# A change to a kernel

A Trainium2 kernel in Tile. Each change is traced through the code before it is run; then its result is given, and at the end why.

## The inputs

From the reference program:

~~~python
D_MODEL = 1024
BATCH = 1
SEQ = 512
DEPTH = 2
HEAD_DIM = 64
ROPE_THETA = 10000.0
NORM_EPS = 1e-6
BLOCK = 128
A_HEADS = 6
IDX_HEADS = 8
IDX_DIM = 64
TOPK_MAX = 256
B_GROUPS = ((128, 1), (512, 4), (2048, 16))
B_HEADS_PER_GROUP = 4
B_HEADS = B_HEADS_PER_GROUP * len(B_GROUPS)
C_HEADS = 8
C_KV_HEADS = 2
C_WINDOW = 128
N_BRANCHES = 3
D_FF = 4 * D_MODEL
IN_WIDTHS = (A_HEADS * HEAD_DIM, HEAD_DIM, HEAD_DIM,
             IDX_HEADS * IDX_DIM, IDX_DIM, IDX_HEADS,
             B_HEADS * HEAD_DIM, B_HEADS * HEAD_DIM, B_HEADS * HEAD_DIM,
             C_HEADS * HEAD_DIM, C_KV_HEADS * HEAD_DIM, C_KV_HEADS * HEAD_DIM,
             N_BRANCHES * D_MODEL)
IN_WIDTH = sum(IN_WIDTHS)
SB_HEADS = 4
MLA_HEADS = 4
RWKV_HEADS = 8
SB_WIDTH = SB_HEADS * HEAD_DIM
MLA_WIDTH = MLA_HEADS * HEAD_DIM
RWKV_WIDTH = RWKV_HEADS * HEAD_DIM
MIX_WIDTH = SB_WIDTH + MLA_WIDTH + RWKV_WIDTH
MLA_Q_LORA = 192
MLA_KV_LORA = 128
MLA_NOPE_DIM = 64
MLA_ROPE_DIM = 32
def setup_inputs(seed=0):
    out = dict(first_inputs(seed))
    for name, value in second_inputs(seed + 1).items():
        if name != "x":
            out[name + "_2"] = value
    return out
def setup_inputs(seed=0):
    import zlib
    import numpy as np
    out = dict(_drawn_inputs(seed))
    spreads = {}
    factors = {'idx_k_norm': 3.262,
     'sinks': 8.0,
     'mla_q_norm_2': 8.0,
     'mla_kv_norm_2': 8.0,
     'rwkv_w2_2': 3.809,
     'rwkv_a0_2': 6.695,
     'rwkv_gn_g_2': 8.0,
     'rwkv_gn_b_2': 8.0,
     'ffn_conv_b_2': 8.0}
    for name, (base, spread) in spreads.items():
        noise = np.random.default_rng([zlib.crc32(name.encode()), seed]).standard_normal(out[name].shape)
        drawn = base * np.exp(spread * noise) if base else spread * noise
        out[name] = __import__('jax').numpy.asarray(drawn.astype(out[name].dtype))
    for name, factor in factors.items():
        out[name] = (out[name] * factor).astype(out[name].dtype)
    return out
~~~

## The kernel

This version passes the check below. Parts that the changes do not touch are left out, as marked.

~~~python
import numpy as np
from contextlib import ExitStack
import concourse.bass as bass
import concourse.tile as tile
from concourse import mybir
F32 = mybir.dt.float32
F32R = mybir.dt.float32r
I32 = mybir.dt.int32
AF = mybir.ActivationFunctionType
OP = mybir.AluOpType
AX = mybir.AxisListType
S = 512
D = 1024
NT = S // 128
# ... lines 15 to 90 left out
    at = {"wa": rw + 1536 + N, "gd": rw + 1664 + N, "m0": 768 + N, "m2": 960 + N,
          "m1": np.concatenate([896 + np.arange(64), 1088 + np.arange(32), np.full(32, -1)])}
# ... lines 93 to 111 left out
        self.at, self.parts, self.n = {}, [], 0
    def add(self, name, v):
        v = np.asarray(v, np.float32).reshape(-1, 128)
        self.at[name] = (self.n, v.shape[0])
# ... lines 116 to 152 left out
def layout(ins):
# ... lines 154 to 193 left out
    ct = np.cos(ang).astype(f)
# ... lines 195 to 210 left out
class Clock:
# ... lines 212 to 220 left out
    def keys(ap):
        ap = plain(ap)
        pitch = max(ap.ap[0][0], 1)
        lo = ap.offset % pitch
        hi = lo
        for st, n in list(ap.ap)[1:]:
            d = st * (n - 1)
            lo, hi = lo + min(d, 0), hi + max(d, 0)
        return [(ap.tensor.name, q) for q in range(max(lo * 4 // pitch, 0), min(hi * 4 // pitch, 3) + 1)]
    def ready(self, ap):
        return max(self.w.get(n, (0.0, None))[0] for n in self.keys(ap))
    def done(self, ap):
        return max(x.get((ap.tensor.name, q), (0.0, None))[0] for q in range(4) for x in (self.w, self.r))
# ... lines 234 to 265 left out
        two = op in ("tensor_scalar", "tensor_copy") and not psum
# ... lines 267 to 273 left out
        more = self.TO_PE if e == "tensor" else 0.0
        ki, ko = [n for x in ins for n in self.keys(x)], [n for x in outs for n in self.keys(x)]
        for n, at in [(n, self.w) for n in ki + ko] + [(n, self.r) for n in ko]:
# ... lines 277 to 296 left out
class Flow:
# ... lines 298 to 301 left out
    def keep(self, n):
        self.kept += n - self.cur.kept
        self.cur.kept = n
# ... lines 305 to 307 left out
    def urgent(self, gen):
        self.urgents.append(Task(gen))
# ... lines 310 to 345 left out
    def until(self, cond, when=None):
        ck = self.clock
        while True:
# ... lines 349 to 354 left out
            if cond():
                nxt.append(when())
# ... lines 357 to 359 left out
class Stream:
    LOADS, PARTS, AHEAD, EXTRA = 4, 3, 3, 1
    def __init__(self, K, tiles):
        self.K, self.tiles = K, tiles
# ... lines 364 to 373 left out
    def splitter(self):
        K = self.K
        nc, ck = K.nc, K.clock
        while self.ns < len(self.tiles):
# ... lines 378 to 385 left out
            t = self.st.pop(self.ns)
            while ck.ready(t) > K.flow.now:
                yield "at", ck.ready(t)
            if own:
# ... lines 390 to 393 left out
                self.ring.append(self.ns)
# ... lines 395 to 397 left out
            for H, L, x in parts:
                nc.scalar.activation(H, x, AF.Copy)
# ... lines 400 to 402 left out
            self.parts[self.ns] = [(H, L) for H, L, _ in parts]
# ... lines 404 to 406 left out
            if sums and sums[0] is not None:
                scr = K.ch(name="scr", shape=(128, 2, 128))
                for k in range(4):
                    nc.scalar.activation(scr, t.rearrange("p (o k c) -> p k o c", o=2, k=4)[:, k], AF.Copy,
# ... lines 411 to 414 left out
    def next(self):
        if self.k == 8:
            self.K.flow.until(lambda: self.nu in self.parts,
                              lambda: max(self.K.clock.ready(p[1]) for p in self.parts[self.nu]))
            self.cur = self.parts.pop(self.nu)
# ... lines 420 to 423 left out
        s = slice(i * 128, (i + 1) * 128)
# ... lines 425 to 432 left out
class Held(list):
    def __init__(self, ws, n):
        self.ws, self.n = ws, n
    def __getitem__(self, k):
        while len(self) <= k:
            self.append(self.ws.next())
            self.last = self.ws.nu - 1
        return list.__getitem__(self, k)
HALF = slice(0, 256), slice(256, 512)
ROT = [(i + 16) % 32 for i in range(32)]
class Chunk:
    def __init__(self, ap, slot, arena):
        self.ap, self.slot, self.arena = ap, slot, arena
        self.tensor = ap.tensor
        arena.clock.start_at(ap, arena.since[slot])
    def __del__(self):
        self.arena.since[self.slot] = self.arena.clock.done(self.ap)
        self.arena.free.append(self.slot)
# ... lines 451 to 454 left out
    def rearrange(self, *a, **k):
        return self.ap.rearrange(*a, **k)
def slot(xs, i):
    return lambda v: xs.__setitem__(i, v)
def full(xs):
    return all(x is not None for x in xs)
def plain(x):
    return x.ap if isinstance(x, Chunk) else x
class Arena:
# ... lines 464 to 470 left out
    def take(self, shape, dt, name):
        slot = min(self.free, key=lambda i: self.since[i])
        self.free.remove(slot)
        return Chunk(self.pool.tile(list(shape), dt, name=name, tag=f"{self.name}{slot}", bufs=1), slot, self)
# ... lines 475 to 490 left out
class Kern:
    SPARE = 14
    NX = 3
    RK = 0, 0, 0, 0, 0
# ... lines 495 to 500 stand in the diff
    EX = 3, 3, 4
    def __init__(self, tc, A, at, out, dbg=None, stop=None):
        self.clock = Clock()
        self.tc, self.nc, self.A, self.at, self.out = tc, Engines(tc.nc, self.clock), A, at, out
        self.dbg, self.stop = dbg or {}, stop
        self.flow = Flow(self.clock)
        self.label = None
    def ch(self, dt=F32, name="c", shape=(128, 512)):
        f = self.flow
        if f.cur is not None and f.cur.kept:
            f.keep(f.cur.kept - 1)
        return self.free.take(shape, dt, name)
    def need(self, n):
        f = self.flow
        while f.cur.kept < n:
            if len(self.free) - f.kept >= n - f.cur.kept:
                f.keep(n)
            else:
                yield None
    def room(self, n):
        self.flow.until(lambda: len(self.free) - self.flow.kept >= n)
    def bank(self, shape=(128, 512)):
# ... lines 523 to 526 left out
    def take(self, shape=(128, 512)):
        while len(self.pfree) < 2 or self.pfree.when() > self.flow.now + 0.3:
            yield None
        return self._bank(shape)
    def sm(self, n, name, bufs=4, dt=F32):
        return self.sp.tile([128, n], dt, name=name, tag=f"s{n}_{name}", bufs=bufs)
# ... lines 533 to 546 left out
    def split(self, x, scale=None):
        nc = self.nc
        H, L = self.ch(F32R, "h"), self.ch(F32R, "l")
        if scale is None:
            nc.scalar.activation(H, x, AF.Copy)
# ... lines 552 to 556 left out
    def split_g(self, x, put, scale=None):
# ... lines 558 to 560 left out
        if scale is None:
            nc.scalar.activation(H, x, AF.Copy)
# ... lines 563 to 568 left out
        put((H, L))
        yield 0.6
    def block(self, xs, w=None, half=None, pt=None):
        nc, flow = self.nc, self.flow
# ... lines 573 to 575 left out
        c = slice(0, S) if half is None else HALF[half]
# ... lines 577 to 591 left out
    def pair(self, xs):
        nc, flow = self.nc, self.flow
        ws = [self.ws.hold(8) for _ in range(2)]
        pts = [self.bank() for _ in range(2)]
# ... lines 596 to 608 left out
    def blocks_n(self, xs, halves, n):
        if not halves:
            for _ in range(n):
# ... lines 612 to 615 left out
        for i in range(n):
            ws.append(self.ws.hold(8))
            pts.append(self.block(xs, ws[i], 0))
        while pts:
            w = ws.pop(0)
            yield self.block(xs, w, 1, pts.pop(0))
# ... lines 622 to 626 left out
    def norm_chunk(self, x, j, first=False):
# ... lines 628 to 631 left out
        yield from self.split_g(x, slot(xs, j), self.col(self.ngain, j))
# ... lines 633 to 642 left out
    def col_sums(self, ps, lhs, rhs, n):
        for i in range(NT):
            self.nc.tensor.matmul(ps[:, i, :n], lhs[:, i * 128:(i + 1) * 128], rhs, start=True, stop=True)
    def bcast(self, nat):
# ... lines 647 to 668 left out
        ps = yield from self.take((128, 4, 1))
# ... lines 670 to 684 left out
    def setup(self, es):
# ... lines 686 to 690 left out
        self.sp = es.enter_context(tc.tile_pool(name="sp", bufs=2))
# ... lines 692 to 719 left out
        self.ident, self.ones = cst[:, :128], cst[:, 128:]
# ... lines 721 to 729 left out
    def rope_tables(self):
# ... lines 731 to 742 left out
        c2 = float(np.float32(np.floor((2 * np.pi - c1) * 2 ** 20) / 2 ** 20))
# ... lines 744 to 760 left out
    def rope_g(self, pt, T, put, scale=None):
# ... lines 762 to 785 left out
    def transposed(self, x):
        pt = yield from self.take((128, 4, 128))
        for i in range(NT):
            self.nc.tensor.transpose(pt[:, i, :], x[:, i * 128:(i + 1) * 128], self.ident)
        yield 0.5
        return pt
    def values_g(self, pt, put, n=128):
# ... lines 793 to 801 left out
        tr = yield from self.transposed(x)
# ... lines 803 to 841 left out
        ps = []
# ... lines 843 to 870 left out
        on = self.ch(name="on")
# ... lines 872 to 886 left out
        pt = yield from self.take((128, 4, 128))
# ... lines 888 to 901 left out
    def workers(self, jobs, n, rank=1):
        q = list(jobs)
        def work():
            while q:
                yield from q.pop(0)
                self.flow.keep(0)
        for _ in range(n):
            self.flow.add(work(), rank)
# ... lines 910 to 977 left out
    def jobs_a(self, aq, K, masks, OT, done):
        jobs = []
# ... lines 980 to 989 left out
    def jobs_c(self, cq, B, M, nsnk, snk, l, OT, done):
        jobs = []
# ... lines 992 to 1005 left out
    def dilated_values(self, pt, g, put):
# ... lines 1007 to 1011 left out
        nc.vector.tensor_tensor(x, pt, self.rstdB, op=OP.mult)
        del pt
        yield 0.6
        tr = yield from self.take((128, 4, 128))
# ... lines 1016 to 1028 left out
        runs = [(0, (0, 1)), (1, (2, 3))] if g == 0 else [(0, (0, 1, 2, 3))]
# ... lines 1030 to 1055 left out
        for s, at in sc:
# ... lines 1057 to 1083 left out
        for p, at in pts:
# ... lines 1085 to 1107 left out
    def dilated_out(self, B, OT, done):
# ... lines 1109 to 1113 left out
        ps = yield from self.take((128, 4, 128))
# ... lines 1115 to 1121 left out
        ps = yield from self.take((128, 4, 16))
# ... lines 1123 to 1125 left out
        nat = self.sp.tile([128, 4, 2, 2, 4], F32, name="dnat", bufs=1)
# ... lines 1127 to 1147 left out
        ps = yield from self.take((128, 4, 128))
# ... lines 1149 to 1154 left out
        ps = yield from self.take((128, 4, 8))
# ... lines 1156 to 1197 left out
        nc.scalar.activation(x, pt, AF.Identity, bias=0.0, scale=self.col(f"idx{l}"))
# ... lines 1199 to 1236 left out
    def first_layer(self, l):
        nc, A, flow = self.nc, self.A, self.flow
# ... lines 1239 to 1251 left out
        two = self.pair(xs) if l == 0 else [self.block(xs)]
# ... lines 1253 to 1269 left out
        def b_part(sp):
            for g in range(3):
                for n in "qkv":
                    self.room(4)
                    pt = self.block(xs)
                    put = lambda t, n=n, g=g: Bd.__setitem__((n, sp, g), t)
# ... lines 1276 to 1308 left out
        def branch(b, OT, done, ndone):
            gs = [None] * 8
            for j in range(8):
# ... lines 1312 to 1316 left out
                if b < 2:
                    flow.urgent(gated_g(self.block(OT), gs, j, b))
            if b == 2:
                flow.until(lambda: len(done) == ndone)
                OT = self.all_parts(OT)
                for j in range(8):
                    flow.urgent(gated_g(self.block(OT), gs, j, b))
        b_part(0)
        cq, B = [None] * 4, {}
        for j in range(4):
            self.room(8)
            flow.urgent(self.rope_g(self.block(xs), T, slot(cq, j)))
        flow.urgent(self.rope_g(self.block(xs), T, lambda t, B=B: B.__setitem__("ck", t)))
        flow.urgent(self.values_g(self.block(xs), lambda t, B=B: B.__setitem__("vc", t)))
        nc.vector.tensor_scalar(nsnk, snk, -1.0, None, op0=OP.mult)
        OTc, dc = [], []
        self.workers(self.jobs_c(cq, B, M, nsnk, snk, l, OTc, dc), 2)
# ... lines 1334 to 1353 left out
        for j in range(8):
            flow.urgent(res_g(self.block(m), j, f"h{l}a"))
        del m, gated_g
        xs = self.nxs
        flow.urgent(self.norm_rstd(square=True))
        acc = [None] * 8
        def up_g(pt, put):
# ... lines 1361 to 1367 left out
            yield from self.split_g(r, put)
        def acc_g(pt, j):
            yield from self.need(1)
            a = self.ch(name="pacc")
            nc.scalar.activation(a, pt, AF.Copy)
# ... lines 1373 to 1384 left out
        for half in range(2):
            hid = [None] * 16
            for f in range(16):
                flow.urgent(up_g(self.block(xs), slot(hid, f)))
# ... lines 1389 to 1392 left out
            for j in range(8):
                pt = self.block(hid)
                flow.urgent(acc_g(pt, j) if half == 0 else down_g(pt, j))
# ... lines 1396 to 1402 left out
    def between(self):
        nc, A, flow = self.nc, self.A, self.flow
        self.xs = self.nxs
        flow.urgent(self.norm_rstd())
        self.two = self.kp.tile([128, 2], F32, name="two")
# ... lines 1408 to 1420 left out
    def scaled(self, pt, p=slice(0, 128), scale=1.0):
# ... lines 1422 to 1427 left out
    def spill(self):
# ... lines 1429 to 1432 left out
        while x:
# ... lines 1434 to 1436 left out
            self.side.dma_start(self.xd[8 - len(x)], x.pop(0))
    def fill(self):
        self.x = []
        for j in range(8):
            x = self.ch(name="x")
            self.side.dma_start(x, self.xd[j])
            self.x.append(x)
# ... lines 1444 to 1447 left out
    def shifted_g(self, pt, mu, put, norm):
        nc = self.nc
        if norm:
            c = yield from self.scaled(pt)
            del pt
            yield 0.6
            yield from self.need(1)
            p = self.ch(name="tp")
        else:
            yield from self.need(2)
            c, p = self.ch(name="tc"), self.ch(name="tp")
            nc.scalar.activation(c, pt, AF.Copy)
            del pt
            yield 0.5
        nc.scalar.activation(p[:, :1], c[:, :1], AF.Copy, scale=-1.0)
        nc.gpsimd.tensor_tensor(p[:, 1:], c[:, :S - 1], c[:, 1:], op=OP.subtract)
        yield 1.2
        yield 0.6
# ... lines 1466 to 1471 stand in the diff
        self.xs = None
        R = {"k": [None] * 4, "r": [None] * 4, "v": [None] * 4}
        lora = [self.ch(name="lora") for _ in range(2)]
# ... lines 1475 to 1478 left out
        mu = lambda i: self.col(f"mu{l}", i)
# ... lines 1480 to 1489 left out
        flow.add(self.rwkv_prep(l, R), self.RK[0])
        flow.add(self.rwkv_inverse(R), self.RK[1])
        for _ in range(2):
            flow.add(self.rwkv_pairs(R), self.RK[2])
        flow.add(self.rwkv_state(l, R), self.RK[3])
        flow.add(self.rwkv_out(l, R, OTr, dr), self.RK[4])
        four = self.blocks_n(xs, l > 0, self.NA[0])
        for i, n in enumerate(ORDER):
            pt = next(four) if i < self.NA[0] else self.block(xs)
            j = int(n[1]) if n[1].isdigit() else 0
            if n[0] == "m":
                flow.urgent(self.mla_block(l, pt, j, mc))
            elif n[0] == "s":
                flow.urgent(self.sb_block(pt, j, sbx, l == 0))
            elif n == "wa":
                flow.urgent(self.shifted_g(pt, mu(0), put_wa, l == 0))
# ... lines 1506 to 1512 stand in the diff
                    pass
            if n == self.MLA:
# ... lines 1515 to 1518 left out
        self.sb(l, sbx, OTs, ds, lambda: len(dm) == NT and "KR" in R)
        del sbx, mc
        flow.until(lambda: len(dm) == len(ds) == NT)
# ... lines 1522 to 1533 left out
        def rest_g(pt, j, h):
# ... lines 1535 to 1540 left out
            while h not in ln["pm"]:
                yield None
            nc.vector.tensor_tensor(x[:, c], x[:, c], ln["pm"][h][:, :256], op=OP.subtract)
# ... lines 1544 to 1556 left out
            if ln["c"][h] == 8:
                del ln["pm"][h]
            yield 0.4
        def mean_g(h, o):
            while "wB" not in R:
# ... lines 1562 to 1568 left out
                nc.vector.tensor_scalar(wB, w[:, 4, :, None].to_broadcast([128, 4, 128]), 1.0 / D, None, op0=OP.mult)
# ... lines 1570 to 1573 left out
            pm = yield from self.take()
            for m in range(4):
                nc.tensor.matmul(pm[:, :256], R["wB"][:, m, :], o[m][:, c], start=(m == 0), stop=False)
            while not all(first):
                yield None
            nc.tensor.matmul(pm[:, :256], self.mean, self.lacc[:, c], start=False, stop=True)
            self.ln["pm"][h] = pm
            del pm
            yield 0.5
        for j in range(8):
            flow.urgent(part_g(self.block(o), j))
# ... lines 1585 to 1588 left out
        for h in range(2):
            flow.until(lambda: len(dr) >= 2 * h + 2)
            if h == 0:
                self.room(8)
                o = [(self.ch(F32R, "h"), self.ch(F32R, "l"), [False, False]) for _ in range(4)]
            for m in range(4):
                self.split_half(OTr[m], o[m], h)
            flow.urgent(mean_g(h, list(OTr)))
# ... lines 1597 to 1600 left out
            for j in range(8):
                if h == 0:
                    ws.append(self.ws.hold(4))
                flow.urgent(rest_g(self.block(o, ws[j], h), j, h))
# ... lines 1605 to 1607 left out
            flow.urgent(self.lnorm_g(h))
        del o, ws, OTr, OTs, OTm, R
        def act_g(pt, f, put):
# ... lines 1611 to 1620 left out
            put(c)
            yield 0.5
        def gate_g(pt, c, put):
            while not c:
                yield None
            t = c.pop()
# ... lines 1627 to 1629 left out
            yield from self.split_g(t, put)
# ... lines 1631 to 1633 left out
        for f in range(22):
            c = []
            flow.urgent(act_g(next(four) if f < self.NA[1] // 2 else self.block(xs), f, c.append))
            flow.urgent(gate_g(next(four) if f < self.NA[1] // 2 else self.block(xs), c, slot(hid, f)))
            if f == self.NA[1] // 2 - 1:
                for _ in four:
# ... lines 1640 to 1642 left out
        def res_g(pt, j, h=None):
            c = slice(0, S) if h is None else HALF[h]
# ... lines 1645 to 1651 left out
        for j in range(6):
            flow.urgent(res_g(self.block(hid), j))
        self.ws.extra = self.EX[2]
        w = {}
        for h in range(2):
            for j in (6, 7):
                if h == 0:
                    w[j] = self.ws.hold(22)
                flow.urgent(res_g(self.block(hid, w[j], h), j, h))
# ... lines 1661 to 1672 left out
    def lsum(self, j, h):
        nc, ln = self.nc, self.ln
        hs = (0, 1) if h is None else (h,)
        if h is None and (ln["n"][0] > 0) == (ln["n"][1] > 0):
            hs = (None,)
# ... lines 1678 to 1691 left out
    def center_g(self, h):
# ... lines 1693 to 1696 left out
        pm = yield from self.take()
# ... lines 1698 to 1724 left out
        ps = yield from self.take((128, 2, 1))
# ... lines 1726 to 1779 left out
    def mla_block(self, l, pt, a, mc):
        nc = self.nc
        p = slice(0, 64 if a == 1 else 128)
# ... lines 1783 to 1790 left out
        if a == 1:
            kr = mc["kr"] = self.ch(name="kr")
            nc.scalar.activation(kr[64:96], pt[64:96], AF.Copy)
        mc["sq", a], mc["cg", a] = sq, cg
        yield 1.0
    def mla(self, l, mc, OT, done):
        nc, A, flow = self.nc, self.A, self.flow
        T, Q, K, V = {}, {}, {}, []
# ... lines 1799 to 1803 left out
        def prep():
# ... lines 1805 to 1813 left out
            for i in range(NT):
                t = slice(i * 128, (i + 1) * 128)
# ... lines 1816 to 1827 left out
            q = [self.ch(name="mq") for _ in range(4)]
            for m in range(3):
# ... lines 1830 to 1833 left out
                if m < 2:
                    nc.scalar.activation(q[2 * m][:64], pt[:64], AF.Copy)
                    nc.scalar.activation(q[2 * m + 1][:64], pt[64:], AF.Copy)
                    del pt
                    yield 1.0
                else:
                    ro = []
                    yield from self.rope_g(pt, T, ro.append)
                    del pt
                    yield 0.1
                    for h in range(4):
                        nc.scalar.activation(q[h][64:96], ro[0][32 * h:32 * h + 32], AF.Copy)
# ... lines 1846 to 1851 left out
            nc.scalar.activation(rB, pb, AF.Copy)
            del pb, uqA, uqB, ro, q
            yield 0.5
            k = [self.ch(name="mk") for _ in range(4)]
# ... lines 1856 to 1864 left out
            r = slice(64, 96)
# ... lines 1866 to 1875 left out
            for a in range(2):
# ... lines 1877 to 1882 left out
                nc.vector.tensor_tensor(v, pt, rs[:, 1, 2 * a:2 * a + 2, None].to_broadcast([128, 2, 256]), op=OP.mult)
                del pt
                V.append(v)
                yield 0.6
        del C, Sn
        flow.urgent(prep())
        jobs = []
        for i in range(NT):
            def make(h, i=i):
                n = (i + 1) * 128
# ... lines 1893 to 1899 stand in the diff
            t = yield from self.scaled(pt, scale=0.125 if n < 2 else 1.0)
            yield from self.need(1)
        else:
            yield from self.need(2)
            t = self.ch(name="sbx")
            nc.scalar.activation(t, pt, AF.Copy, scale=0.125 if n < 2 else 1.0)
        del pt
        yield 0.5
        if n >= 4:
            yield 0.1
            tr = yield from self.transposed(t)
            t = self.ch(name="sbv", shape=(128, 4, 128))
            nc.scalar.activation(t, tr, AF.Copy)
            del tr
            yield 0.5
        qkv[n // 2][n % 2] = t
    def sb(self, l, qkv, OT, done, gate):
        q, k, v = qkv
        past = self.const(512, 256)
# ... lines 1919 to 1925 stand in the diff
        n = (i + 1) * 128
        dg = slice(n - 128, n)
        def job(h):
# ... lines 1929 to 1931 left out
                yield None
            if st["o"] is None:
# ... lines 1934 to 1940 stand in the diff
            w, kp = self.ch(name="w"), self.ch(name="kp")
            nc.scalar.activation(kp[:, :n], ps[:, :n], AF.Sigmoid, scale=-1.0)
# ... lines 1943 to 1948 left out
            nc.vector.tensor_tensor_scan(cum[:, n - 2::-1], kp[:, n - 1:0:-1], self.zeros(n - 1), 1.0,
                                         op0=OP.mult, op1=OP.add)
# ... lines 1951 to 1956 stand in the diff
                nc.tensor.transpose(pt[:, a * 128:(a + 1) * 128], w[:, a * 128:(a + 1) * 128], self.ident)
            yield n / 1200.0
            yield from self.need(1)
            p = self.ch(name="pT")
            nc.scalar.activation(p[:, :n], pt[:, :n], AF.Copy)
# ... lines 1962 to 1970 left out
            if st["n"] == 4:
                yield from self.out_tile(st, 4, OT, i)
                done.append(i)
        return [job(h) for h in range(4)]
    def rwkv_prep(self, l, R):
        nc = self.nc
        K = INV_SQRT_E_HALF
# ... lines 1978 to 1987 left out
        def decay(j):
            yield from self.need(5)
            lora, wa = R["lora"], R["wa"]
            cj = slice(j * 128, (j + 1) * 128)
            pw = yield from self.take()
            nc.tensor.matmul(pw, lora[0][:64, cj], wa[:64], start=True, stop=True)
            yield 0.9
            u, cs = self.ch(name="u"), self.ch(name="cs")
            nc.scalar.activation(u, pw, AF.Tanh, bias=hw[:, j:j + 1], scale=0.5)
            del pw
            yield 0.5
            nc.vector.tensor_scalar(u, u, 1.0, None, op0=OP.add)
            for c in range(NT):
                t = slice(c * 128, (c + 1) * 128)
                nc.vector.tensor_tensor_scan(cs[:, t], u[:, t], self.zeros(128), 0.0, op0=OP.add, op1=OP.add)
            pa = yield from self.take()
            nc.tensor.matmul(pa, lora[0][64:, cj], wa[64:], start=True, stop=True)
            yield 0.9
            a = ag[j] = self.ch(name="a")
            nc.scalar.activation(a, pa, AF.Tanh, bias=ha[:, j:j + 1], scale=0.5)
            del pa, lora, wa
            bm = self.sp.tile([128, 2, 4], F32, name="bm", bufs=4)
            nc.vector.tensor_scalar(bm[:, 0], cs[:, 63::128], K, None, op0=OP.mult)
            nc.vector.tensor_scalar(bm[:, 1], cs[:, 63::128], -K, None, op0=OP.mult)
            yield 0.5
            E2, E3 = self.ch(name="E2"), self.ch(name="E3")
            nc.vector.tensor_scalar(a, a, 0.5, 0.5, op0=OP.mult, op1=OP.add)
            for c in range(NT):
                t = slice(c * 128, (c + 1) * 128)
                nc.scalar.activation(E2[:, t], cs[:, t], AF.Exp, bias=bm[:, 0, c:c + 1], scale=-K)
                nc.scalar.activation(E3[:, t], cs[:, t], AF.Exp, bias=bm[:, 1, c:c + 1], scale=K)
                if c == 1:
                    yield 0.6
            nc.scalar.activation(ep[:, j], bm[:, 0], AF.Exp)
            nc.scalar.activation(em[:, j], bm[:, 1], AF.Exp)
            e2[j], e3[j] = E2, E3
# ... lines 2024 to 2030 stand in the diff
                yield None
            yield from self.need(1)
            if pn is None:
                pn = yield from self.take((128, 4, 8))
# ... lines 2035 to 2037 left out
            self.col_sums(pn[:, :, 2 * j:2 * j + 2], q, self.two, 2)
            yield 1.0
        n2 = self.sp.tile([128, 4, 8], F32, name="n2", bufs=2)
        nc.vector.tensor_scalar(n2, pn, 1e-12, None, op0=OP.max)
        del pn, q
# ... lines 2043 to 2045 left out
        for i in range(NT):
            nc.tensor.transpose(pr[:8, i * 128:(i + 1) * 128], rn[:, i, :], self.ident)
# ... lines 2048 to 2051 left out
        nc.scalar.activation(rT[:8], pr[:8], AF.Copy)
# ... lines 2053 to 2055 left out
        R.pop("wa")
        R["lora"][0] = None
        f = self.sp.tile([128, 4, 4], F32, name="fdec", bufs=2)
        for j in range(4):
            nc.vector.tensor_tensor(f[:, j, :3], e2[j][:, 127:511:128], em[:, j, 1:], op=OP.mult)
# ... lines 2061 to 2075 stand in the diff
            R["k"][j] = R["r"][j] = ag[j] = None
            kk, t = self.ch(name="kk"), self.ch(name="t")
            nc.vector.tensor_scalar(t, a, -1.0, self.col(f"k_a{l}", j), op0=OP.add, op1=OP.mult)
            yield 0.9
            nc.vector.scalar_tensor_tensor(kk, k, self.col(f"k_k{l}", j), rb, op0=OP.mult, op1=OP.mult)
            del rb
            nc.vector.scalar_tensor_tensor(k, t, 1.0, k, op0=OP.add, op1=OP.mult)
            yield 1.0
            nc.gpsimd.tensor_tensor(a, kk, a, op=OP.mult)
            nc.vector.scalar_tensor_tensor(t, r, self.col(f"r_k{l}", j), k, op0=OP.mult, op1=OP.mult)
            E2, E3 = e2[j], e3[j]
            e2[j] = e3[j] = None
            for c2 in range(2):
                s = slice(c2 * 256, c2 * 256 + 256)
                KR[j][c2] = self.ch(name="KR", shape=(128, 2, 2, 128))
                kv, ev = kk[:, s].rearrange("p (c t) -> p c t", c=2), E2[:, s].rearrange("p (c t) -> p c t", c=2)
                nc.vector.tensor_tensor(KR[j][c2][:, :, 0, 1:], kv[:, :, 1:], ev[:, :, :127], op=OP.mult)
# ... lines 2093 to 2100 stand in the diff
                s = slice(c2 * 256, c2 * 256 + 256)
                nc.vector.tensor_tensor(KR[j][c2][:, :, 1, :], r[:, s].rearrange("p (c t) -> p c t", c=2),
# ... lines 2103 to 2119 stand in the diff
        Dm = [self.ch(name="D", shape=(128, 16, 32)) for _ in range(2)]
        def gather(c, g):
            for qd in range(4):
                p = slice(32 * qd, 32 * qd + 32)
                for hf in range(2):
                    a0 = 32 * qd + 16 * hf
                    u0 = 8 * c + 4 * g
                    nc.scalar.activation(Dm[hf][p, :, u0:u0 + 4].rearrange("p t u -> p u t"),
                                         AT[c][g][p, :, a0:a0 + 16], AF.Copy)
                if qd == 1:
                    yield 0.6
        last = None
        for c in range(NT):
# ... lines 2133 to 2139 stand in the diff
                nc.vector.tensor_tensor(t, ps, msk[:, None, :128].to_broadcast([128, 4, 128]), op=OP.mult)
                del ps, t
# ... lines 2142 to 2147 left out
        Du = [self.ch(name="Du", shape=(128, 16, 32)) for _ in range(2)]
        X = [self.ch(name="X", shape=(128, 16, 32)) for _ in range(2)]
# ... lines 2150 to 2156 left out
        tmp = [self.ch(name="tmp") for _ in range(2)]
        for jc in range(31):
# ... lines 2159 to 2161 left out
            for hf in range(2):
# ... lines 2163 to 2167 left out
                nc.vector.tensor_tensor(tv, Du[hf][:, lo:, jc:jc + 1].to_broadcast([128, m, w]),
                                        row[:, None, :].to_broadcast([128, m, w]), op=OP.mult)
                todo.append((X[hf][:, lo:, :w], tv))
# ... lines 2171 to 2179 left out
        def expand(c, g):
# ... lines 2181 to 2184 left out
            for qd in range(4):
                p = slice(32 * qd, 32 * qd + 32)
                for hf in range(2):
                    a0 = 32 * qd + 16 * hf
                    u0 = 8 * c + 4 * g
                    nc.scalar.activation(tt[p, :, a0:a0 + 16],
                                         Du[hf][p, :, u0:u0 + 4].rearrange("p t u -> p u t"), AF.Copy)
# ... lines 2192 to 2194 left out
            for lev in range(2):
                px = yield from self.take((128, 4, 128))
                for j in range(4):
                    nc.tensor.transpose(px[:, j, :], tt[:, j, :], self.ident)
                yield from self.need(2)
                xn, ab = self.ch(name="xn", shape=(128, 4, 128)), self.ch(name="ab", shape=(128, 4, 128))
                nc.gpsimd.tensor_tensor(ab, AT[c][g].ap, low[:, None, lev * 128:lev * 128 + 128]
                                        .to_broadcast([128, 4, 128]), op=OP.mult)
                yield 0.5
                nc.scalar.activation(xn, px, AF.Copy)
                del px
# ... lines 2206 to 2211 left out
                nc.scalar.activation(un, pu, AF.Copy)
# ... lines 2213 to 2223 left out
        self.workers([expand(c, g) for c in range(NT) for g in range(2)], self.NX, self.RK[1])
    def rwkv_pairs(self, R):
        nc = self.nc
        bf = [slice(0, 64), slice(64, 128)]
        while "Du" not in R or not full(R["v"]):
            yield None
        while R.setdefault("pc", 0) < NT:
            c = R["pc"]
# ... lines 2232 to 2272 stand in the diff
        Ms = None
        while "KR" not in R:
# ... lines 2275 to 2277 left out
        KR = R["KR"]
        for c in range(NT):
# ... lines 2280 to 2286 stand in the diff
                if c:
                    nc.tensor.matmul(px[:, 2 * j:2 * j + 2, :], KR[j][c // 2][:, c % 2, 0, :], Ms[:, j, :],
# ... lines 2289 to 2295 stand in the diff
            xn = self.ch(name="xn", shape=(128, 8, 64))
            nc.scalar.activation(xn, px, AF.Copy, scale=-1.0)
            del px
            yield 0.5
            pS = yield from self.take()
            for h in range(8):
                nc.tensor.matmul(pS[:, hs[h]], R["TT", c, h % 2][:, h // 2, :], xn[:, h, :], start=True, stop=True)
            yield 1.7
            yield from self.need(1)
            sa = self.ch(name="sa")
            nc.scalar.activation(sa, pS, AF.Copy)
            del pS, xn
            yield 0.5
            if c + 1 < NT:
                pm = yield from self.take((128, 4, 128))
# ... lines 2311 to 2317 stand in the diff
                if c:
                    nc.tensor.matmul(py[:, 2 * j:2 * j + 2, :], KR[j][c // 2][:, c % 2, 1, :], Ms[:, j, :],
# ... lines 2320 to 2328 stand in the diff
                yield from self.need(3)
                fb, Mn = self.ch(name="fb", shape=(128, 4, 128)), self.ch(name="Ms", shape=(128, 4, 128))
                nc.gpsimd.tensor_tensor(fb, blk[:, None, :128].to_broadcast([128, 4, 128]),
                                        R["f"][:, :, c:c + 1].to_broadcast([128, 4, 128]), op=OP.mult)
                if c:
                    nc.vector.tensor_tensor(Mn, Ms.ap, pm, op=OP.add)
                    nc.vector.tensor_tensor(Mn, Mn, fb, op=OP.mult)
                else:
                    nc.vector.tensor_tensor(Mn, pm, fb, op=OP.mult)
                Ms = Mn
                del Mn, fb, pm
            yield from self.need(1)
            y = self.ch(name="y", shape=(128, 8, 64))
            sm = self.sm(8, "gs")
            nc.vector.tensor_reduce(sm, py, axis=AX.X, op=OP.add)
# ... lines 2344 to 2357 stand in the diff
        while ("TT", 0, 0) not in R:
            yield None
# ... lines 2360 to 2363 left out
            self.side.dma_start(t, bass.AP(tensor=gn.tensor, offset=gn.offset + l * 1024 + i * 512, ap=[[0, 128], [1, 512]]))
        for c in range(NT):
# ... lines 2366 to 2372 stand in the diff
            yield 0.5
            s2 = self.sm(8, "gs2")
            nc.vector.tensor_reduce(s2, yq, axis=AX.X, op=OP.add)
# ... lines 2376 to 2383 stand in the diff
            yf, qf = y.rearrange("p h d -> p (h d)"), yq.rearrange("p h d -> p (h d)")
            nc.vector.tensor_tensor(yf, yf, gng, op=OP.mult)
            yield 1.2
            nc.vector.tensor_tensor(yf, yf, gnb, op=OP.add)
            nc.vector.tensor_tensor(yf, yf, qf, op=OP.add)
            while "gd" not in R:
                yield None
            pg = yield from self.take()
# ... lines 2392 to 2398 stand in the diff
            del y, yf
    def run(self):
        nc = self.nc
        with ExitStack() as es:
            self.setup(es)
            self.norm_start("attn_norm0")
            for j in range(8):
                self.flow.urgent(self.norm_chunk(self.h[j], j, True))
            self.sin = self.cos = None
            self.flow.urgent(self.rope_tables())
# ... lines 2409 to 2422 left out
def body(tc, A, at, out, dbg=None, stop=None):
# ... lines 2424 to 2428 left out
    arrays, at = layout(inputs)
# ... lines 2430 to 2439 left out
~~~

## The check

Each version is built for the chip and then run in the instruction-level simulator with its race detector on. The run must end, and the outputs must be finite and agree with the reference within bounds. A version can fail by a data race, a semaphore race, a deadlock, NaN or inf, wrong values, a read of memory that it has not written, or a refusal by the build. The simulator fills memory that was never written with NaN and refuses most reads of bytes that still belong to an earlier tile. Tile gives a tile its slot at its first write; tiles of one tag take their slots in the order in which the code first writes them, while other ready work may be reordered; a deadlock over slots is found when the kernel is built.

## Change 1, to the kernel above

~~~diff
--- before.py
+++ after.py
@@ -495,6 +495,7 @@
     MLA = "m2"
     SIDE = "sync"
     LATE = 12
+    NW = 3, 3, 2, 2
     NCH = 79
     NA = 5, 6
     SLACK = 3.0, 1.0
@@ -1466,6 +1467,16 @@
         nc.vector.scalar_tensor_tensor(p, p, mu, c, op0=OP.mult, op1=OP.add)
         put(p)
         yield 0.6
+    def turned_g(self, pt, mu, put, norm):
+        t = []
+        yield from self.shifted_g(pt, mu, t.append, norm)
+        del pt
+        yield from self.need(1)
+        v = self.ch(name="vt", shape=(128, 4, 128))
+        tr = yield from self.transposed(t.pop())
+        self.nc.scalar.activation(v, tr, AF.Copy)
+        put(v)
+        yield 0.5
     def second_layer(self, l):
         nc, A, flow = self.nc, self.A, self.flow
         xs = self.xs
@@ -1506,7 +1517,8 @@
             elif n == "gd":
                 flow.urgent(self.shifted_g(pt, mu(1), put_gd, l == 0))
             else:
-                flow.urgent(self.shifted_g(pt, mu({"k": 2, "r": 6, "v": 10}[n[0]] + j), slot(R[n[0]], j), l == 0))
+                g = self.turned_g if n[0] == "v" else self.shifted_g
+                flow.urgent(g(pt, mu({"k": 2, "r": 6, "v": 10}[n[0]] + j), slot(R[n[0]], j), l == 0))
             del pt
             if i == self.NA[0] - 1:
                 for _ in four:
@@ -1893,7 +1905,7 @@
                 return [(Q["q"][h][:96, i * 128:(i + 1) * 128], K["k"][h][:96, :n], causal[:, (3 - i) * 128:],
                          [V[a // 2][:, a % 2, h * 64:(h + 1) * 64] for a in range(i + 1)])], h, None
             jobs += self.tile_jobs(4, make, 4, OT, i, done, scale=qs[:, i:i + 1], gate=lambda: len(V) == 2)
-        self.workers(jobs, 3)
+        self.workers(jobs, self.NW[0])
     def sb_block(self, pt, n, qkv, norm):
         nc = self.nc
         if norm:
@@ -1919,7 +1931,7 @@
         jobs = []
         for i in range(NT):
             jobs += self.sb_jobs(i, q, k, v, past, OT, done, lambda: gate() and full(q) and full(k) and full(v))
-        self.workers(jobs, 3)
+        self.workers(jobs, self.NW[1])
     def sb_jobs(self, i, q, k, v, past, OT, done, gate):
         nc = self.nc
         st = {"o": None, "n": 0, "den": None}
@@ -1934,7 +1946,7 @@
                 self.nout -= 1
                 st["o"] = self._bank((128, 512))
             b = slice((h % 2) * 64, (h % 2) * 64 + 64)
-            yield from self.need(4)
+            yield from self.need(3)
             ps = yield from self.take()
             nc.tensor.matmul(ps[:, :n], q[h // 2][b, i * 128:(i + 1) * 128], k[h // 2][b, :n], start=True, stop=True)
             yield n / 600.0
@@ -1951,6 +1963,7 @@
             nc.vector.tensor_tensor(w[:, dg], w[:, dg], past[:, :128], op=OP.mult)
             nc.vector.tensor_tensor(w[:, :n], w[:, :n], cum[:, :n], op=OP.mult)
             del kp, cum
+            self.flow.keep(1)
             yield 0.6 + n / 320.0
             pt = yield from self.take()
             for a in range(i + 1):
@@ -2024,7 +2037,7 @@
             left[0] -= 1
             del u, cs, a, E2, E3
             yield 0.2
-        self.workers([decay(j) for j in range(4)], 2, self.RK[0])
+        self.workers([decay(j) for j in range(4)], self.NW[2], self.RK[0])
         pn = None
         for j in range(4):
             while R["k"][j] is None:
@@ -2061,15 +2074,15 @@
         R["f"] = f
         yield 0.5
         KR = [[None, None] for _ in range(4)]
-        bh, kh = [None] * 4, [None] * 4
+        BK = [[None, None] for _ in range(4)]
         bon = self.sp.tile([128, 4, 8], F32, name="bon", bufs=2)
-        R["bon"], R["bh"], R["kh"], R["KR_"] = bon, bh, kh, KR
+        R["bon"], R["BK"], R["pn"] = bon, BK, []
         R["msk"] = self.const(1538, 512)
         left[0] = 4
         def keys(j):
             while R["r"][j] is None:
                 yield None
-            yield from self.need(4)
+            yield from self.need(6)
             rb = yield from self.take()
             nc.tensor.matmul(rb, sel[:8, j * 128:(j + 1) * 128], rT[:8], start=True, stop=True)
             k, a, r = R["k"][j], ag[j], R["r"][j]
@@ -2093,8 +2106,11 @@
                 nc.vector.tensor_tensor(KR[j][c2][:, :, 0, 0:1], kv[:, :, 0:1], ep[:, j, 2 * c2:2 * c2 + 2, None],
                                         op=OP.mult)
             yield 1.2
-            nc.gpsimd.tensor_tensor(a, a, E3, op=OP.mult)
-            nc.gpsimd.tensor_tensor(k, k, E3, op=OP.mult)
+            for c2 in range(2):
+                s = slice(c2 * 256, c2 * 256 + 256)
+                BK[j][c2] = self.ch(name="BK", shape=(128, 2, 256))
+                nc.gpsimd.tensor_tensor(BK[j][c2][:, 0], a[:, s], E3[:, s], op=OP.mult)
+                nc.gpsimd.tensor_tensor(BK[j][c2][:, 1], k[:, s], E3[:, s], op=OP.mult)
             pb = yield from self.take((128, 4, 2))
             self.col_sums(pb, t, self.two, 2)
             for c2 in range(2):
@@ -2103,17 +2119,16 @@
                                         E2[:, s].rearrange("p (c t) -> p c t", c=2), op=OP.mult)
             yield 1.8
             nc.vector.tensor_copy(bon[:, :, 2 * j:2 * j + 2], pb)
-            bh[j], kh[j] = a, k
             left[0] -= 1
             if not left[0]:
                 R["KR"] = KR
-        self.workers([keys(j) for j in range(4)], 2, self.RK[0])
+        self.workers([keys(j) for j in range(4)], self.NW[3], self.RK[0])
     def rwkv_inverse(self, R):
         nc = self.nc
         bf = [slice(0, 64), slice(64, 128)]
         while "KR" not in R:
             yield None
-        KR, bh = R["KR"], R["bh"]
+        KR, BK = R["KR"], R["BK"]
         yield from self.need(10)
         msk = R["msk"]
         AT = [[None, None] for _ in range(NT)]
@@ -2133,7 +2148,7 @@
             for g in range(2):
                 ps = yield from self.take((128, 4, 128))
                 for j in range(4):
-                    nc.tensor.matmul(ps[:, j, :], bh[j][bf[g], c * 128:(c + 1) * 128],
+                    nc.tensor.matmul(ps[:, j, :], BK[j][c // 2][bf[g], 0, c % 2 * 128:c % 2 * 128 + 128],
                                      KR[j][c // 2][bf[g], c % 2, 0, :], start=True, stop=True)
                 yield 0.9
                 t = AT[c][g] = self.ch(name="AT", shape=(128, 4, 128))
@@ -2232,41 +2247,52 @@
             R["pc"] += 1
             while len(self.free) - self.flow.kept < (0 if c <= R.get("yc", 0) else self.SPARE):
                 yield None
-            yield from self.need(11)
-            KR, msk = R["KR"], R["msk"]
-            ct = slice(c * 128, (c + 1) * 128)
+            yield from self.need(8)
+            KR, BK, msk = R["KR"], R["BK"], R["msk"]
+            ct = slice(c % 2 * 128, c % 2 * 128 + 128)
             AB = []
-            for h in range(8):
-                j, b = h // 2, bf[h % 2]
-                ps = yield from self.take()
-                nc.tensor.matmul(ps[:, :128], R["bh"][j][b, ct], KR[j][c // 2][b, c % 2, 1, :], start=True, stop=True)
-                nc.tensor.matmul(ps[:, 128:384], R["kh"][j][b, ct], KR[j][c // 2][b, c % 2].rearrange("p a t -> p (a t)"),
-                                 start=True, stop=True)
-                yield 0.6
-                yield from self.need(1)
-                t = self.ch(name="AB")
-                nc.vector.tensor_tensor(t[:, :384], ps[:, :384], msk[:, 128:512], op=OP.mult)
+            for i in range(6):
+                ps = yield from self.take((128, 4, 128))
+                if i < 2:
+                    for a in range(4):
+                        nc.tensor.matmul(ps[:, a, :], BK[a][c // 2][bf[i], 0, ct], KR[a][c // 2][bf[i], c % 2, 1, :],
+                                         start=True, stop=True)
+                else:
+                    for a in range(2):
+                        j, b = i // 2 * 2 - 2 + a, bf[i % 2]
+                        nc.tensor.matmul(ps[:, 2 * a:2 * a + 2, :], BK[j][c // 2][b, 1, ct], KR[j][c // 2][b, c % 2],
+                                         start=True, stop=True)
+                yield 0.9
+                t = self.ch(name="AB", shape=(128, 4, 128))
+                if i < 2:
+                    nc.vector.tensor_tensor(t, ps, msk[:, None, 128:256].to_broadcast([128, 4, 128]), op=OP.mult)
+                else:
+                    nc.vector.tensor_tensor(t.rearrange("p (a b) t -> p a (b t)", a=2),
+                                            ps.rearrange("p (a b) t -> p a (b t)", a=2),
+                                            msk[:, None, 256:512].to_broadcast([128, 2, 256]), op=OP.mult)
                 AB.append(t)
                 del ps, t
-                yield 0.4
+                yield 0.6
             nat = []
-            for src in (R["v"], R["bh"], R["kh"]):
+            for i in range(2):
                 px = yield from self.take((128, 4, 128))
                 for j in range(4):
-                    nc.tensor.transpose(px[:, j, :], src[j][:, ct], self.ident)
+                    nc.tensor.transpose(px[:, j, :], BK[j][c // 2][:, i, ct], self.ident)
                 yield 0.4
-                yield from self.need(1)
                 t = self.ch(name="nat")
                 nc.scalar.activation(t.rearrange("p (a b) -> p a b", a=4), px, AF.Copy)
                 nat.append(t)
                 del px, t
                 yield 0.5
             R["AB", c], R["nat", c] = AB, nat
-            del AB, nat, src, KR, msk
-            R["pn"] = R.get("pn", 0) + 1
-            if R["pn"] == NT:
-                for n in ("v", "bh", "kh", "msk"):
-                    R[n] = None
+            R["pn"].append(c)
+            for i in range(2):
+                if c // 2 == i and {2 * i, 2 * i + 1} <= set(R["pn"]):
+                    for j in range(4):
+                        BK[j][i] = None
+            del AB, nat, KR, BK, msk
+            if len(R["pn"]) == NT:
+                R["msk"] = None
     def rwkv_state(self, l, R):
         nc = self.nc
         hs = [slice(h * 64, h * 64 + 64) for h in range(8)]
@@ -2280,7 +2306,8 @@
             while any(k not in R for k in (("nat", c), ("TT", c, 0), ("TT", c, 1))):
                 yield None
             AB = R.pop(("AB", c))
-            vN, bN, kN = R["nat", c]
+            bN, kN = R.pop(("nat", c))
+            V = R["v"]
             xn, sa, y = {}, None, None
             px = yield from self.take((128, 8, 64))
             for j in range(4):
@@ -2289,7 +2316,7 @@
                                      start=True, stop=True)
                 for g in range(2):
                     h = 2 * j + g
-                    nc.tensor.matmul(px[:, h, :], AB[h][:, 128:256], vN[:, hs[h]], start=not c, stop=True,
+                    nc.tensor.matmul(px[:, h, :], AB[2 + j // 2 * 2 + g][:, j % 2 * 2, :], V[j][:, c, hs[g]], start=not c, stop=True,
                                      skip_group_check=True)
             yield 2.5
             yield from self.need(2)
@@ -2311,7 +2338,7 @@
                 for j in range(4):
                     cj = slice(j * 128, (j + 1) * 128)
                     nc.tensor.matmul(pm[:, j, :], bN[:, cj], sa[:, cj], start=True, stop=False)
-                    nc.tensor.matmul(pm[:, j, :], kN[:, cj], vN[:, cj], start=False, stop=True)
+                    nc.tensor.matmul(pm[:, j, :], kN[:, cj], V[j][:, c, :], start=False, stop=True)
                 yield 1.7
             py = yield from self.take((128, 8, 64))
             for j in range(4):
@@ -2320,9 +2347,9 @@
                                      start=True, stop=True)
                 for g in range(2):
                     h = 2 * j + g
-                    nc.tensor.matmul(py[:, h, :], AB[h][:, :128], sa[:, hs[h]], start=not c, stop=False,
+                    nc.tensor.matmul(py[:, h, :], AB[g][:, j, :], sa[:, hs[h]], start=not c, stop=False,
                                      skip_group_check=True)
-                    nc.tensor.matmul(py[:, h, :], AB[h][:, 256:384], vN[:, hs[h]], start=False, stop=True,
+                    nc.tensor.matmul(py[:, h, :], AB[2 + j // 2 * 2 + g][:, j % 2 * 2 + 1, :], V[j][:, c, hs[g]], start=False, stop=True,
                                      skip_group_check=True)
             yield 3.0
             if c + 1 < NT:
@@ -2344,14 +2371,13 @@
             nc.vector.tensor_scalar(sm, sm, 1.0 / 64, None, op0=OP.mult)
             nc.vector.tensor_tensor(y, py, sm[:, :, None].to_broadcast([128, 8, 64]), op=OP.subtract)
             R["y", c] = y
-            R["nat", c] = vN
             R["yc"] = c + 1
             if c % 2:
                 for j in range(4):
                     KR[j][c // 2] = None
             R.pop(("TT", c, 0))
             R.pop(("TT", c, 1))
-            del py, AB, vN, bN, kN, sa, y
+            del py, AB, bN, kN, sa, y
             yield 2.0
     def rwkv_out(self, l, R, OT, done):
         nc = self.nc
@@ -2366,7 +2392,7 @@
             while ("y", c) not in R:
                 yield None
             ct = slice(c * 128, (c + 1) * 128)
-            y, vN = R.pop(("y", c)), R.pop(("nat", c))
+            y = R.pop(("y", c))
             yield from self.need(1)
             yq = self.ch(name="yq", shape=(128, 8, 64))
             nc.scalar.activation(yq, y, AF.Square)
@@ -2376,8 +2402,9 @@
             nc.vector.tensor_scalar(s2, s2, 1.0 / 64, 64e-5, op0=OP.mult, op1=OP.add)
             rg = self.rsqrt(s2, (128, 8), "rg")
             yield 0.8
-            nc.vector.tensor_tensor(yq, vN.rearrange("p (h d) -> p h d", h=8),
-                                    R["bon"][:, c, :, None].to_broadcast([128, 8, 64]), op=OP.mult)
+            for j in range(4):
+                nc.vector.tensor_tensor(yq[:, 2 * j:2 * j + 2], R["v"][j][:, c].rearrange("p (h d) -> p h d", h=2),
+                                        R["bon"][:, c, 2 * j:2 * j + 2, None].to_broadcast([128, 2, 64]), op=OP.mult)
             yield 0.6
             yield 0.6
             nc.vector.tensor_tensor(y, y, rg[:, :, None].to_broadcast([128, 8, 64]), op=OP.mult)
@@ -2392,7 +2419,7 @@
             nc.tensor.matmul(pg, R["gd"][:, ct], R["lora"][1], start=True, stop=True)
             yield 1.2
             nc.vector.tensor_tensor(yf, yf, pg, op=OP.mult)
-            del pg, yq, vN, qf
+            del pg, yq, qf
             yield 0.6
             yield from self.to_parts(yf, 4, OT, c)
             done.append(c)
~~~

### Trace

1. The hunks in order.
- `NW = 3, 3, 2, 2` replaces four literal worker counts with equal values.
- New `turned_g`: `shifted_g`, then `transposed` into a PSUM bank, copy to chunk `vt` (128,4,128).
- The "v" blocks go through `turned_g`, so `R["v"][j]` becomes [token, c, feature].
- `sb_jobs`: `need(4)` to `need(3)`, plus `keep(1)` after `del kp, cum`.
- `keys`: `need(6)`, new chunks `BK[j][c2]` (128,2,256) replace in-place `bh`, `kh`. `R["pn"]` is a list.
- `rwkv_inverse`: lhsT read from `BK`.
- `rwkv_pairs`: `need(8)`, six banks and six `AB` chunks replace eight, two transposes replace three, `BK` freed per half.
- `rwkv_state`: new `AB` indices, `V[j][:, c]` replaces `vN`, `nat` popped.
- `rwkv_out`: four products from `R["v"][j]`.

2. `turned_g`. `transposed` writes `pt[:, i, :]` from `x[:, i*128:(i+1)*128]`, so `V[j][:, c, f]` is token c*128+p, feature j*128+f. The old `vN[:, j*128+f]` held the same value. `vN[:, hs[h]]` with h=2j+g is columns j*128+g*64, which equals `V[j][:, c, hs[g]]`. The ScalarE copy writes all 4×128 columns before `put(v)`. `turned_g` holds `pt` until `shifted_g` returns, so the bank is released later. This is likely a delay only: `shifted_g` takes no bank itself, but it waits on chunks, and holders of chunks can wait for a bank.

3. `BK` writes. For c2=0,1 GpSimd writes `[:, 0]` = a·E3 and `[:, 1]` = k·E3 over columns c2*256 to c2*256+255, so both halves are written, with all operands in SBUF. The size is 512 fp32, one chunk. Was `k` or `a` read after the old in-place product? The printed later lines read `t`, `r`, `E2`, `pb`, and none reads `k` or `a`. `keys` allocates kk, t, 2 KR, 2 BK = 6, matching `need(6)`. The two GpSimd writes go to disjoint columns of the same partitions.

4. `rwkv_inverse` index. c=0: `BK[j][0][.,0,0:128]`. c=1: `BK[j][0]`, 128:256. c=3: `BK[j][1]`, 128:256, tokens 384–511. All match the old `c*128` slices. Can `BK[j][i] = None` come first? Pairs wait on `"Du" in R`. The line setting it is left out, but `Du` is allocated after the loop that builds every `AT`, so the `BK` matmuls are traced by then.

5. Scores in `rwkv_pairs`. i=0,1: four matmuls with lhsT `BK[a][..][bf[i], 0, ct]`, rhs the r part, head 2a+i into `ps[:, a]`, masked by `msk[128:256]` as the old columns 0:128 were. i=2: j=0,1 with b=bf[0]. i=3: j=0,1 with bf[1]. i=4: j=2,3 with bf[0]. i=5: j=2,3 with bf[1]. Each matmul writes 256 columns (k·kk, k·r), masked by `msk[256:512]` as the old columns 128:384 were. Every bank is fully written, 512 columns.
Bank conflict? The Trainium skill, "PSUM — Partial Sum Buffer", states that writes from different row tiles into one bank collide. Within each i the row range `b` is fixed, so one bank sees one row tile. Each matmul has `start=True, stop=True` on its own columns, and a later start clears bits, not data.
Is the rhs without `rearrange` legal? It is [64, 2, 128], contiguous, and the output is [128, 2, 128], 256 elements on each side. Dim 0 alone carries the partitions.

6. Reads in `rwkv_state`. `AB[2 + j//2*2 + g][:, j%2*2]`: j=0,g=0 gives AB[2] slot 0. j=1,g=1 gives AB[3] slot 2 (i=3, a=1, j=1, bf[1]). j=3,g=0 gives AB[4] slot 2 (i=4, a=1, j=3). Slot +1 is k·r, the old 256:384. `AB[g][:, j]` is head 2j+g, the old `[:128]`. All indices agree. The start flags and matmul order are unchanged: for c>0, j's start matmul writes columns 2j..2j+1 and sets their bits, and the adds follow before the next start. For c=0, `py[:, h]` starts, then accumulates at once.

7. `nat`. i=0 transposes b, i=1 transposes k, unpacked as `bN, kN`, same order. Six plus two chunks equal `need(8)`, so the inner `need(1)` calls are not missed. `R.pop(("nat", c))` has no later reader, since `rwkv_out` drops its pop. State waits for `("nat", c)`, which pairs produce only after `full(R["v"])`, so `V` is complete.

8. Freeing `BK`. With two pair workers, c is appended only after its reads are traced, and half i clears only when both 2i and 2i+1 are in `pn`. For order 0,1: cleared at c=1. For order 1,0: cleared at c=0. No traced read follows the clear. Reuse goes through the tag with `bufs=1`, and Tile orders it by release.

9. `rwkv_out`. j=0..3 write `yq[:, 2j:2j+2]` from `V[j][:, c]` viewed (h=2, d=64) times `bon[:, c, 2j:2j+2]`, covering all eight heads. These overwrite `yq` after `tensor_reduce(s2, yq)`, a tracked dependency on one tile. `R["v"]` is no longer set to None, so it stays valid through c=3.

10. `sb_jobs` chunk count. `need(3)` covers w, kp and cum. The allocation of `cum` is left out. `keep(1)` follows two releases with no yield between them, so the reserved chunk is free for `pT`, and `need(1)` passes at once.

11. Arena pressure, 79 chunks. Four `vt` chunks now live to the end of the layer, but the old `vN` chunk per c is gone. When `o` takes eight chunks after `room(8)`, up to four more are held than before. `BK` is 8 chunks against 8 for `bh`+`kh`, with a, k, E2, E3 released per job. The per-job peak is two higher, and each pair job is three lower. Could `need(6)` or `room(8)` stall for good? Other flows release chunks as they finish. `BK` half 0 is freed after c=1, earlier than the old arrays. The allocations in the omitted lines prevent a full total, so no stall is shown by the printed lines.

12. Weighing. No index, mask, flag or unwritten read fault was found. The riskiest new access is four row-tiled matmuls sharing one bank, closed by the fixed `bf[i]` and `b = bf[i % 2]` per bank. The residual risk is a chunk or bank stall at build from steps 2 and 11, possible but not shown. The forecast is a pass.

Verdict before the run: it passes the check (chance of passing: 77 in 100).

### Result

The version passed the check.

## Why change 1 passed

A near version failed with a data race:

~~~text
PsumBankConflict: PSUM bank conflict (core 0): PE WRITE(ps_16078) and the earlier PE WRITE(ps_16078) both use PSUM bank 2, partitions 0-31, and nothing orders them: the earlier instruction is PE instruction #8659 and engine PE is only synchronized with PE instructions through #8643. PSUM collision: two Tensor Engine matmuls from different row tiles (stationary operands at SBUF partitions 0 and 64, tiling mode 64x128) write the same PSUM bank quadrant (partitions 0-127 and 0-127) without ordering. The PE array runs different row tiles of one tiling mode concurrently; on trn2 this is NRT error 1004 (PSUM_COLLISION) at 4 or more fp32 columns per matmul and silently wrong sums at 1-2 columns.
[cut]
~~~

From that version to this one:

~~~diff
--- before.py
+++ after.py
@@ -2256,11 +2256,11 @@
                 if i < 2:
                     for a in range(4):
-                        j, b = 2 * i + a // 2, bf[a % 2]
-                        nc.tensor.matmul(ps[:, a, :], BK[j][c // 2][b, 0, ct], KR[j][c // 2][b, c % 2, 1, :],
+                        nc.tensor.matmul(ps[:, a, :], BK[a][c // 2][bf[i], 0, ct], KR[a][c // 2][bf[i], c % 2, 1, :],
                                          start=True, stop=True)
                 else:
                     for a in range(2):
-                        nc.tensor.matmul(ps[:, 2 * a:2 * a + 2, :], BK[i - 2][c // 2][bf[a], 1, ct],
-                                         KR[i - 2][c // 2][bf[a], c % 2], start=True, stop=True)
+                        j, b = i // 2 * 2 - 2 + a, bf[i % 2]
+                        nc.tensor.matmul(ps[:, 2 * a:2 * a + 2, :], BK[j][c // 2][b, 1, ct], KR[j][c // 2][b, c % 2],
+                                         start=True, stop=True)
                 yield 0.9
                 t = self.ch(name="AB", shape=(128, 4, 128))
@@ -2317,5 +2317,5 @@
                 for g in range(2):
                     h = 2 * j + g
-                    nc.tensor.matmul(px[:, h, :], AB[2 + j][:, 2 * g, :], V[j][:, c, hs[g]], start=not c, stop=True,
+                    nc.tensor.matmul(px[:, h, :], AB[2 + j // 2 * 2 + g][:, j % 2 * 2, :], V[j][:, c, hs[g]], start=not c, stop=True,
                                      skip_group_check=True)
             yield 2.5
@@ -2348,7 +2348,7 @@
                 for g in range(2):
                     h = 2 * j + g
-                    nc.tensor.matmul(py[:, h, :], AB[h // 4][:, h % 4, :], sa[:, hs[h]], start=not c, stop=False,
+                    nc.tensor.matmul(py[:, h, :], AB[g][:, j, :], sa[:, hs[h]], start=not c, stop=False,
                                      skip_group_check=True)
-                    nc.tensor.matmul(py[:, h, :], AB[2 + j][:, 2 * g + 1, :], V[j][:, c, hs[g]], start=False, stop=True,
+                    nc.tensor.matmul(py[:, h, :], AB[2 + j // 2 * 2 + g][:, j % 2 * 2 + 1, :], V[j][:, c, hs[g]], start=False, stop=True,
                                      skip_group_check=True)
             yield 3.0
~~~

The weak place is the new packing in `rwkv_pairs`, where several 64-row matmuls share one `ps` bank. The rule comes from the Trainium skill, "PSUM — Partial Sum Buffer", and the message agrees with it: TensorE writes from different row tiles of one tiling mode into one bank × quadrant collide, and queue order does not separate them.

The lines that keep it right tie the row range to the bank index: `bf[i]` for `i < 2` and `b = bf[i % 2]` after that. Every matmul into one `ps` then reads the same 64 partitions.

The near version tied the range to the index inside the bank, `bf[a % 2]` and `bf[a]`. Matmuls `a = 0` and `a = 1` wrote one tile with stationary operands at partitions 0 and 64, as the message reports for `ps_16078` in bank 2. The message does not name the source line. Either branch fits, likely `i < 2`, which is traced first.

The base kernel was protected by `j, b = h // 2, bf[h % 2]` with a fresh `take()` per head.

The readers follow the regrouping. `AB[g][:, j, :]` is head 2j+g. For j=3, g=1, `AB[2 + j // 2 * 2 + g]` is AB[5], slot 2, written by i=5, a=1. A chip run: not run.

The trace in hindsight. Step 5 decided it: it raised the row-tile collision and closed it with the fixed `b` per bank, the point on which the near version failed. One detail of step 11 is false: the four `vt` chunks do not live to the end of the layer, because `del o, ws, OTr, OTs, OTm, R` drops `R` before the blocks of `act_g` and `gate_g`; its doubt about `room(8)` does not depend on this.

Some steps rested on left-out lines: step 4 (where `"Du"` is set), step 2 (`scaled`, which `shifted_g` calls, is omitted), step 10 (allocation of `cum`), and step 11 (no full chunk total).

The result settles the open doubt of steps 2, 11 and 12: the build found enough chunks and banks with `need(6)`, `need(8)` and the four long-lived `vt` chunks.

To carry over. When a change packs several matmuls with 64-partition operands into one PSUM tile, list each matmul's operand start partition per bank. For matmuls of one tiling mode that write the same bank × quadrant with nothing ordering them, the partition slice must not depend on the index inside the bank: let it depend on the index that takes the bank, and the reader's indices must follow that grouping.
